# A change to a kernel

A Trainium2 kernel in Tile for eight cores. Each change is traced through the code before it is run; then its result is given, and at the end why.

## The reference

~~~python
import jax, jax.numpy as jnp
from jax import lax
import numpy as np
D_MODEL = 1024
BATCH = 1
SEQ = 512
DEPTH = 2
N_MIXERS = 2
N_HEADS = 16
HEAD_DIM = D_MODEL // N_HEADS
ATTN_WIDTH = N_HEADS * HEAD_DIM
Q_BLOCK = 128
POOL_WINDOWS = (2, 4, 8, 16)
N_POOL_GROUPS = len(POOL_WINDOWS)
POOL_GROUP_DIM = D_MODEL // N_POOL_GROUPS
D_FF = ((8 * D_MODEL // 3 + 255) // 256) * 256
N_ATTN_LAYERS = (DEPTH + 1) // 2
N_POOL_LAYERS = DEPTH // 2
EPS = 1e-6
kernel_name = "stickbreak_pool_interleaved_trunk"
def rmsnorm(x, g):
    xf = x.astype(jnp.float32)
    y = xf * lax.rsqrt(jnp.mean(xf * xf, axis=-1, keepdims=True) + EPS)
    return (y * g.astype(jnp.float32)).astype(x.dtype)
def stick_breaking_attention(h, w_qkv, q_gain, k_gain, w_o):
    B, S, _ = h.shape
    qkv = jnp.einsum('bsd,de->bse', h, w_qkv).reshape(B, S, 3, N_HEADS, HEAD_DIM)
    q = rmsnorm(qkv[:, :, 0], q_gain).transpose(0, 2, 1, 3)
    k = rmsnorm(qkv[:, :, 1], k_gain).transpose(0, 2, 1, 3)
    v = qkv[:, :, 2].transpose(0, 2, 1, 3)
    scale = HEAD_DIM ** -0.5
    n_blocks = S // Q_BLOCK
    q_blocks = q.reshape(B, N_HEADS, n_blocks, Q_BLOCK, HEAD_DIM).transpose(2, 0, 1, 3, 4)
    key_pos = jnp.arange(S)
    def one_block(args):
        q_blk, blk_idx = args
        q_pos = blk_idx * Q_BLOCK + jnp.arange(Q_BLOCK)
        z = jnp.einsum('bhqd,bhkd->bhqk', q_blk, k).astype(jnp.float32) * scale
        mask = key_pos[None, :] < q_pos[:, None]
        log_1m = jnp.where(mask, jax.nn.log_sigmoid(-z), 0.0)
        tail = lax.cumsum(log_1m, axis=3, reverse=True) - log_1m
        a = jnp.where(mask, jnp.exp(jax.nn.log_sigmoid(z) + tail), 0.0)
        return jnp.einsum('bhqk,bhkd->bhqd', a.astype(v.dtype), v)
    o = lax.map(one_block, (q_blocks, jnp.arange(n_blocks)))
    o = o.transpose(1, 3, 0, 2, 4).reshape(B, S, ATTN_WIDTH)
    return jnp.einsum('bse,ed->bsd', o, w_o)
def multiscale_pool_mixer(h, w_grp, scale):
    B, S, D = h.shape
    hf = h.astype(jnp.float32).reshape(B, S, N_POOL_GROUPS, POOL_GROUP_DIM)
    csum = jnp.cumsum(hf, axis=1)
    pos = jnp.arange(S)
    pooled = []
    for g, w in enumerate(POOL_WINDOWS):
        cg = csum[:, :, g]
        lagged = jnp.pad(cg, ((0, 0), (w, 0), (0, 0)))[:, :S]
        count = jnp.minimum(pos + 1, w).astype(jnp.float32)[None, :, None]
        pooled.append((cg - lagged) / count - hf[:, :, g])
    p = jnp.stack(pooled, axis=2).astype(h.dtype)
    y = jnp.einsum('bsgc,gce->bsge', p, w_grp).reshape(B, S, D)
    return y * scale
def swiglu_ffn(h, w_gu, w_down):
    gu = jnp.einsum('bsd,df->bsf', h, w_gu)
    gate, up = gu[..., :D_FF], gu[..., D_FF:]
    return jnp.einsum('bsf,fd->bsd', jax.nn.silu(gate) * up, w_down)
def setup_float32(seed: int = 0) -> dict:
    key = jax.random.key(0)
    ks = jax.random.split(key, 12)
    f32 = jnp.float32
    x = jax.random.normal(ks[0], (BATCH, SEQ, D_MODEL), f32)
    mix_norm = 1.0 + 0.02 * jax.random.normal(ks[1], (DEPTH, D_MODEL), f32)
    ffn_norm = 1.0 + 0.02 * jax.random.normal(ks[2], (DEPTH, D_MODEL), f32)
    attn_w_qkv = jax.random.normal(ks[3], (N_ATTN_LAYERS, D_MODEL, 3 * ATTN_WIDTH), f32) * D_MODEL ** -0.5
    attn_q_norm = 1.0 + 0.02 * jax.random.normal(ks[4], (N_ATTN_LAYERS, HEAD_DIM), f32)
    attn_k_norm = 1.0 + 0.02 * jax.random.normal(ks[5], (N_ATTN_LAYERS, HEAD_DIM), f32)
    attn_w_o = jax.random.normal(ks[6], (N_ATTN_LAYERS, ATTN_WIDTH, D_MODEL), f32) * ATTN_WIDTH ** -0.5
    pool_w = jax.random.normal(ks[7], (N_POOL_LAYERS, N_POOL_GROUPS, POOL_GROUP_DIM, POOL_GROUP_DIM), f32) * POOL_GROUP_DIM ** -0.5
    pool_scale = 1.0 + 0.02 * jax.random.normal(ks[8], (N_POOL_LAYERS, D_MODEL), f32)
    ffn_w_gu = jax.random.normal(ks[9], (DEPTH, D_MODEL, 2 * D_FF), f32) * D_MODEL ** -0.5
    ffn_w_down = jax.random.normal(ks[10], (DEPTH, D_FF, D_MODEL), f32) * D_FF ** -0.5
    return {"x": x, "mix_norm": mix_norm, "ffn_norm": ffn_norm,
            "attn_w_qkv": attn_w_qkv, "attn_q_norm": attn_q_norm, "attn_k_norm": attn_k_norm,
            "attn_w_o": attn_w_o, "pool_w": pool_w, "pool_scale": pool_scale,
            "ffn_w_gu": ffn_w_gu, "ffn_w_down": ffn_w_down}
def reference_float32(x, mix_norm, ffn_norm, attn_w_qkv, attn_q_norm, attn_k_norm, attn_w_o,
              pool_w, pool_scale, ffn_w_gu, ffn_w_down):
    for i in range(DEPTH):
        j = i // N_MIXERS
        h = rmsnorm(x, mix_norm[i])
        if i % N_MIXERS == 0:
            x = x + stick_breaking_attention(h, attn_w_qkv[j], attn_q_norm[j], attn_k_norm[j], attn_w_o[j])
        else:
            x = x + multiscale_pool_mixer(h, pool_w[j], pool_scale[j])
        h = rmsnorm(x, ffn_norm[i])
        x = x + swiglu_ffn(h, ffn_w_gu[i], ffn_w_down[i])
    return x
_drawn_inputs = setup_float32
def setup_float32(seed=0):
    import zlib
    import numpy as np
    out = dict(_drawn_inputs(seed))
    spreads = {}
    factors = {'mix_norm': 2.856,
     'ffn_norm': 3.239,
     'attn_q_norm': 8.0,
     'attn_k_norm': 8.0,
     'pool_scale': 5.133}
    for name, (base, spread) in spreads.items():
        noise = np.random.default_rng([zlib.crc32(name.encode()), seed]).standard_normal(out[name].shape)
        drawn = base * np.exp(spread * noise) if base else spread * noise
        out[name] = __import__('jax').numpy.asarray(drawn.astype(out[name].dtype))
    for name, factor in factors.items():
        out[name] = (out[name] * factor).astype(out[name].dtype)
    return out
def setup_inputs():
    return {k: jnp.asarray(v).astype(jnp.bfloat16) for k, v in setup_float32(0).items()}
def reference(**inputs):
    out = reference_float32(**{k: v.astype(jnp.float32) for k, v in inputs.items()})
    return jax.tree.map(lambda v: v.astype(jnp.bfloat16), out)
~~~

## The kernel

This version passes the check below. Parts that the changes do not touch are left out, as marked.

~~~python
import numpy as np
import ml_dtypes
from concourse import mybir, bass
BF = mybir.dt.bfloat16
F16 = mybir.dt.float16
F32 = mybir.dt.float32
ALU = mybir.AluOpType
AF = mybir.ActivationFunctionType
GROUPS = [list(range(8))]
P = 128
D = 1024
S = 512
NC_ = 8
H = 2
T = S // H
OWN = T // NC_
HALO = 16
NB = OWN // 16 + 1
# ... lines 19 to 32 left out
def _bf_consts():
    ident = np.eye(128, dtype=np.float32)
    k = np.arange(128)
    upper = (k[:, None] > k[None, :]).astype(np.float32)
# ... lines 37 to 40 left out
    for b in range(2):
        m = np.zeros((128, 32), np.float32)
        m[:, 16 * b:16 * b + 16] = sel
        sel32.append(m)
    return np.concatenate([ident, upper, block, *masks, sel, *sel32], axis=1)
def _core_tables():
    rows = []
    for c in range(NC_):
        inv = []
        for h in range(H):
            t = h * T + c * OWN + np.arange(OWN)
            inv += [1.0 / np.minimum(t + 1, w) for w in (2, 8, 4, 16)]
        rows.append(np.concatenate(inv + [np.full(1, 0.0 if c == 0 else 1.0)]))
    return np.stack(rows).astype(np.float32)
def kernel(tc, ins, outs):
# ... lines 56 to 61 left out
    TW = tab_np.shape[1]
    tab_d = nc.inline_tensor(tab_np, name="core_tab")
    pid = nc.sync.partition_id()
    pid_a = nc.scalar.partition_id()
    ENG = mybir.EngineType
    with (
        tc.sbuf_pool(name="sb", bufs=1) as sb,
        tc.sbuf_pool(name="wk", bufs=2) as wk,
        tc.psum_pool(name="ps", bufs=1) as ps,
        tc.manual_schedule(engines={ENG.PE, ENG.Activation, ENG.DVE}),
    ):
        x_sb = wk.tile([P, 4, D], BF, name="x_sb", tag="big")
        for b in range(4):
            nc.sync.dma_start(out=x_sb[:, b, :], in_=x[0, b * 128:(b + 1) * 128, :])
        cst = sb.tile([P, W], BF, name="cst")
        nc.scalar.dma_start(out=cst[:, 0:128], in_=cst_d[:, 0:128])
        ident = cst[:, 0:128]
        upper = cst[:, 128:256]
        blk64 = cst[:, 256:384]
        msk = [cst[:, 384 + 64 * h:448 + 64 * h] for h in range(2)]
        sel = cst[:, 512:528]
        sel32 = [cst[:, 528 + 32 * b:560 + 32 * b] for b in range(2)]
        prm = sb.tile([44, P], BF, name="prm")
        nc.scalar.dma_start(out=prm[0:16, :], in_=ins["mix_norm"][:, :].rearrange("l (c p) -> (l c) p", p=P))
        nc.scalar.dma_start(out=prm[16:32, :], in_=ins["ffn_norm"][:, :].rearrange("l (c p) -> (l c) p", p=P))
        for r, name in ((32, "attn_q_norm"), (33, "attn_k_norm")):
            nc.gpsimd.dma_start(out=prm[r:r + 1, :].rearrange("o (i d) -> o i d", i=2), in_=ins[name][:, :].unsqueeze(1).broadcast_to([1, 2, 64]))
        nc.scalar.preload_act_table_set("natural_log_exp_and_others")
        wraw = wk.tile([P, 8, 384], BF, name="wraw", tag="big")
        wqkv = sb.tile([P, 8, 384], F16, name="wqkv")
        wsrc = ins["attn_w_qkv"][0].rearrange("(c p) e -> p c e", p=P)
        for i in range(3):
            nc.sync.dma_start(out=wraw[:, :, i * 128:(i + 1) * 128], in_=wsrc[:, :, bass.ds(pid * 128 + i * 1024, 128)])
            if i == 1:
                nc.sync.dma_start(out=cst[:, 128:W], in_=cst_d[:, 128:W])
        xres = [sb.tile([NB * 16, D], BF, name=f"xres{h}") for h in range(H)]
        tab = sb.tile([P, TW], F32, name="tab")
        nc.sync.dma_start(out=tab[:], in_=tab_d[bass.ds(pid, 1), :].broadcast_to([P, TW]))
        wo = sb.tile([P, D], BF, name="wo")
        nc.sync.dma_start(out=wo[:], in_=ins["attn_w_o"][0])
        for h in range(H):
            nc.sync.dma_start(out=xres[h][HALO:, :], in_=x[0, bass.ds(pid * OWN + h * T, OWN), :])
            if h == 0:
                prev = ((pid + 7) % 8) * OWN + (OWN - HALO)
            else:
                prev = pid * OWN + (h * T - HALO)
            nc.sync.dma_start(out=xres[h][0:HALO, :], in_=x[0, bass.ds(prev, HALO), :])
        wgu = [sb.tile([P, 8, 2 * FC], BF, name=f"wgu{l}") for l in range(2)]
        wdn = [sb.tile([P, 3, D], BF, name=f"wdn{l}") for l in range(2)]
        wp_raw = wk.tile([P, 8, 256], BF, name="wp_raw", tag="big")
        wp = sb.tile([P, 8, 256], F16, name="wp")
        psc = sb.tile([P, D], BF, name="psc")
        def load_ffn(l):
            src = ins["ffn_w_gu"][l].rearrange("(c p) f -> p c f", p=P)
            for g in range(2):
                for q in range(2):
                    nc.sync.dma_start(out=wgu[l][:, 4 * q:4 * q + 4, g * FC:(g + 1) * FC],
                                      in_=src[:, 4 * q:4 * q + 4, bass.ds(pid * FC + g * FF, FC)])
            nc.sync.dma_start(out=wdn[l][:, 0:2, :], in_=ins["ffn_w_down"][l, 0:256, :].rearrange("(k p) d -> p k d", p=P))
            nc.sync.dma_start(out=wdn[l][0:96, 2, :], in_=ins["ffn_w_down"][l, 256:352, :])
        load_ffn(0)
        nc.sync.dma_start(out=wp_raw[:], in_=ins["pool_w"][0].rearrange("g (k p) e -> p (g k) e", p=P))
        nc.sync.dma_start(out=psc[:], in_=ins["pool_scale"][:, :].broadcast_to([P, D]))
        load_ffn(1)
        ones = sb.tile([P, S], BF, name="ones")
        nc.vector.memset(ones[:], 1.0)
        oned = sb.tile([P, P], BF, name="oned")
        nc.vector.memset(oned[:], 1.0 / D)
        epst = sb.tile([P, 1], F32, name="epst")
        nc.vector.memset(epst[:], EPS)
        warm = ps.tile([P, S], F32, name="warm", tag="mm", bufs=6)
        for i in range(7):
            nc.tensor.matmul(warm[:], lhsT=ones[:, 0:128], rhs=ones[:], start=True, stop=True)
        def rsqrt_act(out, in_, bias=0.0):
            nc.scalar.activation(out, in_, AF.Ln, bias=bias)
            return nc.scalar.activation(out, out, AF.Exp, scale=-0.5)
        ss = sb.tile([P, 4], F32, name="ss")
        xT = sb.tile([P, 8, S], BF, name="xT")
        def load_block(b):
            junk = wk.tile([P, D], BF, name="junk")
            nc.scalar.activation(junk[:], x_sb[:, b, :], AF.Square, accum_out=ss[:, b:b + 1])
            t_ps = ps.tile([P, 8, P], BF, name="t_ps", tag="mm", bufs=6)
# ... lines 144 to 161 stand in the diff
                cs = slice(i * 128, (i + 1) * 128)
                eng.tensor_scalar(wqkv[:, c, cs], wraw[:, c, cs], gmix[0][:, c:c + 1], None, op0=ALU.mult)
        ms = sb.tile([P, 4], F32, name="ms")
        rx = sb.tile([P, 4], F32, name="rx")
        epsb = sb.tile([P, 4, P], BF, name="epsb")
# ... lines 167 to 181 stand in the diff
            for c in cs:
                nc.tensor.matmul(pq[i][:], lhsT=wqkv[:, c, i * 128:(i + 1) * 128], rhs=xT[:, c, :], start=c == 0, stop=c == 7)
        def mean_sq(i):
            nc.tensor.matmul(pm_[i][:], lhsT=blk64, rhs=sqq[i][:], start=True, stop=False, skip_group_check=True)
            for b in range(4):
                nc.tensor.matmul(pm_[i][:, b * 128:(b + 1) * 128], lhsT=epsb[:, b, :], rhs=ident, start=False, stop=b == 3, skip_group_check=True)
        pv = ps.tile([P, 4, 128], F32, name="pv", tag="mm", bufs=6)
        def proj_v(b):
            for c in range(8):
                nc.tensor.matmul(pv[:, b, :], lhsT=xT[:, c, b * 128:(b + 1) * 128], rhs=wqkv[:, c, 256:384],
                                 start=b == 0 and c == 0, stop=b == 3 and c == 7, skip_group_check=True)
        proj(0, range(8))
        nc.scalar.activation(sqq[0][:], pq[0][:], AF.Square)
# ... lines 195 to 214 stand in the diff
        shared = [t[:] for e in recv for t in e] + [t[:] for e in hall for t in e] + [t[:] for t in oall]
        with tc.collective(replica_groups=GROUPS, shared_outs=shared, sems=14 * H) as cc:
            sem = iter(cc.sems)
            def exchange(out, in_, **kw):
# ... lines 219 to 226 stand in the diff
                else:
                    nc.scalar.activation(out, in_, AF.Copy)
            def new_padded(name, k, h):
                t = sb.tile([P, k, 128 * (NB - 1) + HALO], BF, name=f"{name}{h}")
                return t
            def block_cols(t, k, rows, b):
                if b == 0:
                    return t[0:rows, k, 128 * (NB - 2):128 * (NB - 1)]
                if b == NB - 1:
                    return t[0:rows, k, 128 * (NB - 2) + HALO:]
                return t[0:rows, k, 128 * (b - 1):128 * b]
            OFF = [0, 256, 448, 576]
# ... lines 239 to 300 stand in the diff
                if prev is None:
                    nc.vector.memset(pad, 0.0)
                else:
                    nc.vector.tensor_copy(pad, prev[:, :, 128 * (NB - 1):])
            WB = NB * 16
            xr_bank = [ps.tile([P, 512], F32, name=f"xr{h}") for h in range(H)]
            xr = [t[:, 0:8 * WB].rearrange("p (c t) -> p c t", c=8) for t in xr_bank]
            def start_residual(h):
                for c in range(8):
                    nc.tensor.matmul(xr[h][:, c, :], lhsT=xres[h][:, c * 128:(c + 1) * 128], rhs=ident[0:WB, 0:WB],
                                     start=c == 0, stop=False, skip_group_check=True)
            def fold(e, h, b):
                for c in range(8):
                    nc.tensor.matmul(xr[h][:, c, 16 * b:16 * b + 16], lhsT=recv[e][h][:, b, c * 128:(c + 1) * 128], rhs=sel,
                                     start=False, stop=False, skip_group_check=True)
            def mean_square(h, sq, w, slot):
                pm = xr_bank[h][:, 8 * WB + slot:8 * WB + slot + w]
                for c in range(8):
                    nc.tensor.matmul(pm, lhsT=oned[:], rhs=sq[:, c, :], start=False, stop=c == 7, skip_group_check=True)
                return pm
            def rsqrt_dve(pm, w):
                y = wk.tile([P, w], F32, name=f"y{w}")
                xx = wk.tile([P, w], F32, name=f"xx{w}")
                t = wk.tile([P, w], F32, name=f"t{w}")
                e_ = wk.tile([P, w], F32, name=f"e{w}")
                nc.vector.tensor_scalar(xx[:], pm, EPS, None, op0=ALU.add)
                nc.vector.tensor_scalar(y[:].bitcast(I32), xx[:].bitcast(I32), -0.5, RSQRT_MAGIC, op0=ALU.mult, op1=ALU.add)
                nc.vector.tensor_tensor(t[:], y[:], y[:], op=ALU.mult)
                nc.vector.tensor_tensor(e_[:], t[:], xx[:], op=ALU.mult)
                nc.vector.scalar_tensor_tensor(t[:], e_[:], -4.2, e_[:], op0=ALU.add, op1=ALU.mult)
                nc.vector.scalar_tensor_tensor(t[:], t[:], 7.0, e_[:], op0=ALU.add, op1=ALU.mult)
                nc.vector.scalar_tensor_tensor(y[:], t[:], -7.0, y[:], op0=ALU.add, op1=ALU.mult)
                return y
            def bcols(g, w):
                return g.unsqueeze(2).broadcast_to([P, 8, w])
            def brows(r, w):
                return r.unsqueeze(1).broadcast_to([P, 8, w])
            def gather(e, h, xg, r):
                hn = sb.tile([P, 8, OWN], BF, name=f"hn{e}{h}")
                for k in range(2):
                    ks = slice(4 * k, 4 * k + 4)
                    nc.vector.tensor_tensor(hn[:, ks], xg[:, ks], r[:].unsqueeze(1).broadcast_to([P, 4, OWN]), op=ALU.mult)
                    exchange(hall[e][h][:, k], hn[:, ks], repeat="R p c t -> S p R c t")
            acts = {}
            def ffn(l, h):
                act = acts[l, h] = new_padded(f"act{l}_", 3, h)
                pgs = [ps.tile([P, 2, T], F32, name="pg", tag="mm", bufs=6) for _ in FT]
                for k in range(2):
# ... lines 349 to 354 stand in the diff
                        if k == 1:
                            si = wk.tile([P, T], BF, name="si")
                            nc.scalar.activation(si[0:fn], pg[0:fn, 0, :], AF.Silu)
                            sv = si.rearrange("p (s b j) -> p b s j", s=8, b=NB - 1)
                            uv = pg[:, 1, :].rearrange("p (s b j) -> p b s j", s=8, b=NB - 1)
# ... lines 360 to 368 stand in the diff
                    for ms_ in ((0, 1), (2,)):
                        for c, pd in enumerate(pds):
                            for m in ms_:
# ... lines 372 to 380 stand in the diff
                    if prev is None:
                        nc.vector.memset(pad, 0.0)
                    else:
                        nc.vector.tensor_copy(pad, prev[0:rows, ks, 128 * (NB - 1):])
            def after_attention(h):
# ... lines 386 to 412 stand in the diff
                wb = wk.tile([P, 8, WB], F32, name="wb", bufs=1)
                sm = wk.tile([P, 2, 2, 2 * OWN], F32, name="sm", bufs=1)
                inv = tab[:, h * 4 * OWN:(h + 1) * 4 * OWN].rearrange("p (q g t) -> p q g t", q=2, g=2)
                cur, d = hp, 1
                for g in range(4):
                    nxt = (wa, wb)[g % 2]
# ... lines 419 to 424 stand in the diff
                            gg = q + 2 * i
                            nc.vector.tensor_tensor(sm[:, i, q, :].rearrange("p (k t) -> p k t", k=2), nxt[:, 2 * gg:2 * gg + 2, HALO:],
# ... lines 427 to 433 stand in the diff
                            nc.tensor.matmul(xr[h][:, 2 * g + ec, HALO:], lhsT=wp[:, 2 * g + k, ec * 128:(ec + 1) * 128], rhs=pp[:, 2 * g + k, :],
                                             start=False, stop=False, skip_group_check=True)
                sq = wk.tile([P, 8, OWN], BF, name="sq")
# ... lines 437 to 459 stand in the diff
                    evac(c2, ot[:, cs], pf[:])
# ... lines 461 to 529 stand in the diff
~~~

## The check

Each version is built for the chip and then run in the instruction-level simulator with its race detector on. The run must end, and the outputs must be finite and agree with the reference within bounds. A version can fail by a data race, a semaphore race, a deadlock, NaN or inf, wrong values, a read of memory that it has not written, or a refusal by the build. The simulator fills memory that was never written with NaN and refuses most reads of bytes that still belong to an earlier tile. Tile gives a tile its slot at its first write; tiles of one tag take their slots in the order in which the code first writes them, while other ready work may be reordered; a deadlock over slots is found when the kernel is built.

## Change 1, to the kernel above

~~~diff
--- before.py
+++ after.py
@@ -144,18 +144,20 @@
             for c in range(8):
                 nc.tensor.transpose(t_ps[:, c, :], x_sb[:, b, c * 128:(c + 1) * 128], ident)
             nc.vector.tensor_copy(xT[:, :, b * 128:(b + 1) * 128], t_ps[:])
-        for b in range(3):
+        for b in range(2):
             load_block(b)
+        load_block(2)
         prm_ps = ps.tile([P, 44], BF, name="prm_ps", tag="mm", bufs=6)
         nc.tensor.transpose(prm_ps[:, 0:34], prm[0:34, :], ident[0:34, 0:34])
         prc = sb.tile([P, 34], F32, name="prc")
+        nc.vector.tensor_copy(prc[:], prm_ps[:, 0:34])
         load_block(3)
-        nc.vector.tensor_copy(prc[:], prm_ps[:, 0:34])
         gmix = [prc[:, 8 * l:8 * l + 8] for l in range(2)]
         gsc = sb.tile([P, 32], F32, name="gsc")
         gmix1s = gsc[:, 8:16]
         gffns = [gsc[:, 16 + 8 * l:24 + 8 * l] for l in range(2)]
-        qg = sb.tile([P, 1], F32, name="qg")
+        qg = sb.tile([P, 2], F32, name="qg")
+        nc.vector.memset(qg[:], 0.0)
         kg = prc[:, 33:34]
         def scale_w(eng, i):
             for c in range(8):
@@ -167,15 +169,18 @@
         scale_w(nc.vector, 0)
         nc.vector.tensor_scalar(ms[:], ss[:], 1.0 / D, EPS, op0=ALU.mult, op1=ALU.add)
         rsqrt_act(rx[:], ms[:])
-        nc.vector.tensor_scalar(qg[:], prc[:, 32:33], 0.125, None, op0=ALU.mult)
+        for hd in range(2):
+            r = slice(64 * hd, 64 * hd + 64)
+            nc.vector.tensor_scalar(qg[r, hd:hd + 1], prc[r, 32:33], 0.125, None, op0=ALU.mult)
         for b in range(4):
             nc.gpsimd.tensor_scalar(epsb[:, b, :], ones[:, 0:128], ms[:, b:b + 1], EPS, op0=ALU.mult, op1=ALU.mult)
         scale_w(nc.vector, 1)
-        scale_w(nc.gpsimd, 2)
+        scale_w(nc.vector, 2)
         nc.gpsimd.tensor_scalar(gsc[:], prc[:, 0:32], RS_LEAD, None, op0=ALU.mult)
         pq = [ps.tile([P, S], F32, name="pq", tag="mm", bufs=6) for _ in range(2)]
         pm_ = [ps.tile([P, S], F32, name="pm", tag="mm", bufs=6) for _ in range(2)]
-        qkT = [sb.tile([P, S], F16, name=f"qkT{i}") for i in range(2)]
+        qT = [sb.tile([P, S], F16, name=f"qT{i}") for i in range(2)]
+        kT = sb.tile([P, S], F16, name="kT")
         sqq = [wk.tile([P, S], BF, name="sqq") for i in range(2)]
         rq = [wk.tile([P, S], F32, name="rq") for i in range(2)]
         def proj(i, cs):
@@ -195,20 +200,21 @@
         proj(1, range(0, 4))
         mean_sq(0)
         rsqrt_act(rq[0][:], pm_[0][:])
-        nc.vector.scalar_tensor_tensor(qkT[0][:], pq[0][:], qg[:], rq[0][:], op0=ALU.mult, op1=ALU.mult)
+        for hd in range(2):
+            nc.vector.scalar_tensor_tensor(qT[hd][:], pq[0][:], qg[:, hd:hd + 1], rq[0][:], op0=ALU.mult, op1=ALU.mult)
         proj(1, range(4, 8))
         nc.scalar.activation(sqq[1][:], pq[1][:], AF.Square)
         proj_v(0)
         mean_sq(1)
         rsqrt_act(rq[1][:], pm_[1][:])
-        nc.vector.scalar_tensor_tensor(qkT[1][:], pq[1][:], kg, rq[1][:], op0=ALU.mult, op1=ALU.mult)
+        nc.vector.scalar_tensor_tensor(kT[:], pq[1][:], kg, rq[1][:], op0=ALU.mult, op1=ALU.mult)
         for b in range(1, 4):
             proj_v(b)
-        qT, kT = qkT
         v_sb = sb.tile([P, 4, 128], BF, name="v_sb")
-        for b in range(4):
-            nc.vector.tensor_scalar(v_sb[:, b, :], pv[:, b, :], rx[:, b:b + 1], None, op0=ALU.mult)
-        nc.vector.tensor_scalar(xres[0][0:HALO, :], xres[0][0:HALO, :], tab[0:HALO, TW - 1:TW], None, op0=ALU.mult)
+        def evac_v():
+            for b in range(4):
+                nc.vector.tensor_scalar(v_sb[:, b, :], pv[:, b, :], rx[:, b:b + 1], None, op0=ALU.mult)
+            nc.vector.tensor_scalar(xres[0][0:HALO, :], xres[0][0:HALO, :], tab[0:HALO, TW - 1:TW], None, op0=ALU.mult)
         recv = [[sb.tile([P, NB if e < 2 else NB - 1, D], BF, name=f"recv{e}{h}") for h in range(H)] for e in range(3)]
         hall = [[sb.tile([P, 2, NC_, 4, OWN], BF, name=f"hall{e}{h}") for h in range(H)] for e in range(2)]
         oall = [sb.tile([P, 2, 2, 512], BF, name=f"oall{h}") for h in range(H)]
@@ -219,8 +225,11 @@
                 s = next(sem)
                 inc = cc.remote_dma_broadcast_einops(out, in_, remote_sem=s, **kw)
                 cc.wait_inc(s, inc, acquire=[out])
+            clock = [0.0]
+            arrival = {}
             def scatter(e, h, b, src):
                 exchange(recv[e][h][:, b, :], src, rearrange="R (S j) c -> S (R j) c", sizes=dict(S=8))
+                arrival[e, h, b] = clock[0] + 2.1
             def evac(i, out, in_):
                 if i % 2 == 0:
                     nc.vector.tensor_copy(out, in_)
@@ -239,62 +248,65 @@
             NQ = [256, 192, 128, 64]
             def mask(t, h):
                 for o, st in ((0, 256), (448, 128)):
-                    v = t[:, :, o:o + 64 + st].rearrange("p h (i q) -> p h i q", q=64)[:, :, ::st // 64, :]
-                    nc.vector.tensor_tensor(v, v, msk[h].unsqueeze(1).unsqueeze(1).broadcast_to([P, 2, 2, 64]), op=ALU.mult)
-            def attention(h):
-                a_sb = wk.tile([P, 2, 640], BF, name="a_sb")
-                sp = wk.tile([P, 2, 640], BF, name="sp")
-                zz = []
+                    v = t[:, o:o + 64 + st].rearrange("p (i q) -> p i q", q=64)[:, ::st // 64, :]
+                    nc.vector.tensor_tensor(v, v, msk[h].unsqueeze(1).broadcast_to([P, 2, 64]), op=ALU.mult)
+            class Att:
+                pass
+            def att_z(h):
+                t = Att()
+                t.a = wk.tile([P, 2, 640], BF, name="a_sb")
+                t.sp = wk.tile([P, 2, 640], BF, name="sp")
+                z1 = ps.tile([P, 2, 192], F32, name="z1", tag="mm", bufs=6)
+                t.z = []
                 for hd in range(2):
-                    r = slice(64 * hd, 64 * hd + 64)
                     z0 = ps.tile([P, 448], F32, name="z0", tag="mm", bufs=6)
-                    z1 = ps.tile([P, 192], F32, name="z1", tag="mm", bufs=6)
-                    zz.append((z0, z1))
-                    qv = qT[r, :].rearrange("p (b q) -> p b q", b=4)
+                    t.z.append((z0[:], z1[:, hd, :]))
+                    qv = qT[hd].rearrange("p (b q) -> p b q", b=4)
                     for i in range(4):
-                        zt, o = (z0, OFF[i]) if i < 2 else (z1, OFF[i] - 448)
-                        nc.tensor.matmul(zt[:, o:o + NQ[i]], lhsT=kT[r, i * 128:(i + 1) * 128],
-                                         rhs=qv[:, i:4, 64 * h:64 * h + 64], start=i % 2 == 0, stop=i % 2 == 1, skip_group_check=True)
-                for hd in range(2):
-                    for zt, o, w in ((zz[hd][0], 0, 448), (zz[hd][1], 448, 192)):
-                        nc.scalar.activation(sp[:, hd, o:o + w], zt[:], AF.Softplus)
-                for hd in range(2):
-                    for zt in zz[hd]:
-                        nc.scalar.activation(zt[:], zt[:], AF.Softplus, scale=-1.0)
+                        zt, o = (t.z[hd][0], OFF[i]) if i < 2 else (t.z[hd][1], OFF[i] - 448)
+                        nc.tensor.matmul(zt[:, o:o + NQ[i]], lhsT=kT[:, i * 128:(i + 1) * 128], rhs=qv[:, i:4, 64 * h:64 * h + 64],
+                                         start=i == 0 or (i == 2 and hd == 0), stop=i % 2 == 1, skip_group_check=True)
+                return t
+            def att_softplus(t, h, hd):
+                parts = ((t.z[hd][0], 0, 448), (t.z[hd][1], 448, 192))
+                for zt, o, w in parts:
+                    nc.scalar.activation(t.sp[:, hd, o:o + w], zt, AF.Softplus)
+                mask(t.sp[:, hd], h)
+                for zt, o, w in parts:
+                    nc.scalar.activation(zt, zt, AF.Softplus, scale=-1.0)
+            def exp_table():
                 nc.scalar.preload_act_table_set("natural_log_exp_and_others")
-                mask(sp, h)
-                return a_sb, sp, zz
-            def attention2(h, st, prev):
-                a_sb, sp, zz = st
-                for hd in range(2):
-                    for i in range(4):
-                        zt, o = (zz[hd][0], OFF[i]) if i < 2 else (zz[hd][1], OFF[i] - 448)
-                        nc.tensor.matmul(zt[:, o:o + NQ[i]], lhsT=upper, rhs=sp[:, hd, OFF[i]:OFF[i] + NQ[i]],
-                                         start=False, stop=i == 3, skip_group_check=True)
-                        for k in range(i + 1, 4):
-                            nc.tensor.matmul(zt[:, o + NQ[i] - NQ[k]:o + NQ[i]], lhsT=ones[:, 0:128], rhs=sp[:, hd, OFF[k]:OFF[k] + NQ[k]],
-                                             start=False, stop=k == 3, skip_group_check=True)
-                    nc.scalar.activation(a_sb[:, hd, 0:448], zz[hd][0][:], AF.Exp, scale=-1.0)
-                    nc.scalar.activation(a_sb[:, hd, 448:640], zz[hd][1][:], AF.Exp, scale=-1.0)
-                mask(a_sb, h)
+            def att_tail(t, hd):
+                for i in range(4):
+                    zt, o = (t.z[hd][0], OFF[i]) if i < 2 else (t.z[hd][1], OFF[i] - 448)
+                    nc.tensor.matmul(zt[:, o:o + NQ[i]], lhsT=upper, rhs=t.sp[:, hd, OFF[i]:OFF[i] + NQ[i]],
+                                     start=False, stop=i == 3, skip_group_check=True)
+                    for k in range(i + 1, 4):
+                        nc.tensor.matmul(zt[:, o + NQ[i] - NQ[k]:o + NQ[i]], lhsT=ones[:, 0:128], rhs=t.sp[:, hd, OFF[k]:OFF[k] + NQ[k]],
+                                         start=False, stop=k == 3, skip_group_check=True)
+            def att_exp(t, h, hd):
+                nc.scalar.activation(t.a[:, hd, 0:448], t.z[hd][0], AF.Exp, scale=-1.0)
+                nc.scalar.activation(t.a[:, hd, 448:640], t.z[hd][1], AF.Exp, scale=-1.0)
+                mask(t.a[:, hd], h)
+            def att_av(t, h, prev):
                 po = ps.tile([P, 256], F32, name="po", tag="mm", bufs=6)
                 for hd in range(2):
                     for i in range(4):
                         nc.tensor.matmul(po[64 * hd:64 * hd + 64, 256 - NQ[i]:256], lhsT=v_sb[:, i, 64 * hd:64 * hd + 64],
-                                         rhs=a_sb[:, hd, OFF[i]:OFF[i] + NQ[i]], start=i == 0, stop=i == 3, skip_group_check=True)
+                                         rhs=t.a[:, hd, OFF[i]:OFF[i] + NQ[i]], start=i == 0, stop=i == 3, skip_group_check=True)
                 ot = new_padded("oT", 1, h)
                 pov = po.rearrange("p (k s b j) -> p b s j k", k=4, s=8, b=2)
                 for b in range(2):
                     dst = block_cols(ot, 0, P, b + 1).rearrange("p (s j k) -> p s j k", s=8, j=4)
-                    (nc.vector.tensor_copy if b else nc.scalar.copy)(dst, pov[:, b])
+                    nc.vector.tensor_copy(dst, pov[:, b])
                 fill_pad(ot, prev)
                 return ot
-            def attn_out(h, ot, b):
+            def attn_out(h, ot, b, engs):
                 part = wk.tile([P, D], BF, name="part", bufs=4)
                 for c in range(2):
                     pd = ps.tile([P, 512], F32, name="pd", tag="mm", bufs=6)
                     nc.tensor.matmul(pd[:], lhsT=block_cols(ot, 0, P, b), rhs=wo[:, c * 512:(c + 1) * 512], start=True, stop=True)
-                    evac(c, part[:, c * 512:(c + 1) * 512], pd[:])
+                    evac(engs[c], part[:, c * 512:(c + 1) * 512], pd[:])
                 scatter(0, h, b, part[:])
             def fill_pad(t, prev):
                 pad = t[:, :, 128 * (NB - 2):128 * (NB - 2) + HALO]
@@ -349,6 +361,8 @@
                     for m, (f0, fn) in enumerate(FT):
                         pg = pgs[m]
                         for g in range(2):
+                            if g:
+                                yield 0.53
                             for c in range(4):
                                 nc.tensor.matmul(pg[0:fn, g, :], lhsT=wgu[l][:, 4 * k + c, g * FC + f0:g * FC + f0 + fn], rhs=hall[l][h][:, k, :, c, :],
                                                  start=g == 0 and k == 0 and c == 0, stop=g == 1 and k == 1 and c == 3, skip_group_check=True)
@@ -360,9 +374,10 @@
                             for b in range(1, NB):
                                 dst = block_cols(act, m, fn, b).rearrange("p (s j) -> p s j", s=8)
                                 nc.vector.tensor_tensor(dst, sv[0:fn, b - 1], uv[0:fn, b - 1], op=ALU.mult)
-                        yield 1.05
+                        yield 0.53
                 if l == 0:
                     fill_pad_rows(act, acts.get((l, h - 1)))
+                last = 0 if l == 0 else 2
                 for b in ((1, 2, 0) if l == 0 else (1, 2)):
                     part = wk.tile([P, D], BF, name="part", bufs=4)
                     pds = [ps.tile([P, 512], F32, name="pd", tag="mm", bufs=6) for _ in range(2)]
@@ -372,9 +387,10 @@
                                 fn = FT[m][1]
                                 nc.tensor.matmul(pd[:], lhsT=block_cols(act, m, fn, b), rhs=wdn[l][0:fn, m, c * 512:(c + 1) * 512], start=m == 0, stop=m == 2)
                             if m == 2:
-                                evac(c, part[:, c * 512:(c + 1) * 512], pd[:])
+                                evac(c if b == last else 1, part[:, c * 512:(c + 1) * 512], pd[:])
+                    clock[0] += 1.6
                     scatter(l + 1, h, b if l == 0 else b - 1, part[:])
-                    yield 1.6
+                    yield 0.0
             def fill_pad_rows(t, prev):
                 for rows, ks in ((P, slice(0, 2)), (96, slice(2, 3))):
                     pad = t[0:rows, ks, 128 * (NB - 2):128 * (NB - 2) + HALO]
@@ -386,27 +402,36 @@
                 sq = wk.tile([P, 8, OWN], BF, name="sq")
                 xg = wk.tile([P, 8, OWN], F32, name="xg")
                 for b in (1, 2):
+                    yield arrival[0, h, b]
                     cs = slice(16 * b, 16 * b + 16)
                     fold(0, h, b)
                     nc.scalar.activation(sq[:, :, 16 * b - 16:16 * b], xr[h][:, :, cs], AF.Square)
                     nc.vector.tensor_tensor(xg[:, :, 16 * b - 16:16 * b], xr[h][:, :, cs], bcols(gffns[0], 16), op=ALU.mult)
-                    yield 0.2, 0.5
+                    clock[0] += 0.2
+                yield clock[0] + 0.35
                 pm = mean_square(h, sq, OWN, 0)
+                clock[0] += 0.2
                 gather(0, h, xg, rsqrt_dve(pm, OWN))
-                yield 0.2, 0.1
+                yield clock[0] + 1.0
                 fold(0, h, 0)
-                yield 0.2, 3.0
+                clock[0] += 0.2
+                yield clock[0] + 2.2
             x3s = {}
             def pool_layer(h):
                 sq = wk.tile([P, 8, WB], BF, name="sqp")
                 xg = wk.tile([P, 8, WB], F32, name="xgp")
                 for b in (1, 2, 0):
+                    yield arrival[1, h, b]
                     cs = slice(16 * b, 16 * b + 16)
                     fold(1, h, b)
                     nc.scalar.activation(sq[:, :, cs], xr[h][:, :, cs], AF.Square)
                     nc.vector.tensor_tensor(xg[:, :, cs], xr[h][:, :, cs], bcols(gmix1s, 16), op=ALU.mult)
-                    yield 0.2, (1.4 if b else 0.5)
-                r = rsqrt_dve(mean_square(h, sq, WB, OWN), WB)
+                    clock[0] += 0.2
+                yield clock[0] + 0.35
+                pm = mean_square(h, sq, WB, OWN)
+                clock[0] += 0.2
+                r = rsqrt_dve(pm, WB)
+                yield clock[0] + 1.6
                 hp = wk.tile([P, 8, WB], F32, name="hp")
                 nc.vector.tensor_tensor(hp[:], xg[:], brows(r[:], WB), op=ALU.mult)
                 wa = wk.tile([P, 8, WB], F32, name="wa", bufs=1)
@@ -419,6 +444,8 @@
                     a = WINDOWS[g] - 1
                     nc.vector.tensor_tensor(nxt[:, 2 * g:, a:], cur[:, 2 * g:, a:], cur[:, 2 * g:, a - d:WB - d], op=ALU.add)
                     cur, d = nxt, WINDOWS[g]
+                    if g == 1:
+                        yield clock[0] + 1.5
                     if g >= 2:
                         q = g - 2
                         for i in range(2):
@@ -427,7 +454,7 @@
                                                     inv[:, q, i, :].unsqueeze(1).broadcast_to([P, 2, OWN]), op=ALU.mult)
                 pp = wk.tile([P, 8, OWN], BF, name="pp")
                 nc.vector.tensor_tensor(pp[:], sm.rearrange("p i q (k t) -> p (i q k) t", k=2), hp[:, :, HALO:], op=ALU.subtract)
-                yield 0.2, 5.2
+                yield clock[0] + 1.6
                 for g in range(4):
                     for ec in range(2):
                         for k in range(2):
@@ -437,23 +464,29 @@
                 xg = wk.tile([P, 8, OWN], F32, name="xg")
                 nc.scalar.activation(sq[:], xr[h][:, :, HALO:], AF.Square)
                 nc.vector.tensor_tensor(xg[:], xr[h][:, :, HALO:], bcols(gffns[1], OWN), op=ALU.mult)
-                yield 0.5, 0.6
-                gather(1, h, xg, rsqrt_dve(mean_square(h, sq, OWN, OWN + WB), OWN))
+                clock[0] += 0.45
+                yield clock[0] + 0.5
+                pm = mean_square(h, sq, OWN, OWN + WB)
+                clock[0] += 0.2
+                gather(1, h, xg, rsqrt_dve(pm, OWN))
+                yield clock[0] + 2.0
                 x3b = sb.tile([P, 8, OWN], BF, name=f"x3b_{h}")
                 nc.vector.tensor_copy(x3b[:], xr[h][:, :, HALO:])
                 x3s[h] = x3b
-                yield 0.2, 4.0
+                yield clock[0] + 1.2
             def finish(h):
+                yield clock[0] + 1.0
                 ot = sb.tile([OWN, D], BF, name=f"ofin{h}")
                 pfs = [ps.tile([OWN, 512], F32, name="pf", tag="mm", bufs=6) for _ in range(2)]
                 for c2, pf in enumerate(pfs):
                     for i in range(4):
                         nc.tensor.matmul(pf[:, i * 128:(i + 1) * 128], lhsT=x3s[h][:, 4 * c2 + i, :], rhs=ident, start=i == 0, stop=False, skip_group_check=True)
+                clock[0] += 0.5
                 for b in range(2):
+                    yield arrival[2, h, b]
                     for c2, pf in enumerate(pfs):
                         nc.tensor.matmul(pf[:], lhsT=sel32[b], rhs=recv[2][h][:, b, c2 * 512:(c2 + 1) * 512], start=False, stop=b == 1, skip_group_check=True)
-                    if b == 0:
-                        yield 1.0, 1.4
+                    clock[0] += 0.5
                 dst = outs[0][0, h * T:(h + 1) * T, :].rearrange("(r b j) c -> b r j c", r=8, b=2)
                 for c2, pf in enumerate(pfs):
                     cs = slice(c2 * 512, (c2 + 1) * 512)
@@ -461,69 +494,80 @@
                     exchange(oall[h][:, c2], ot[:, cs], repeat="R (b j) c -> S (R j) b c", sizes=dict(b=2))
                     for b in range(2):
                         nc.sync.dma_start(out=dst[b][:, :, cs], in_=oall[h][:, c2, b, :])
-                yield 0.6, 0.0
-            clock = [0.0]
+                yield clock[0]
+            def attention_b(t):
+                for hd in range(2):
+                    yield clock[0] + (1.6 if hd else 0.0)
+                    att_tail(t, hd)
+                    clock[0] += 1.05
+                exp_table()
+                for hd in range(2):
+                    att_exp(t, 1, hd)
+                yield clock[0] + 3.0
+                ot = att_av(t, 1, ots[0])
+                clock[0] += 0.5
+                for b in (1, 2, 0):
+                    yield clock[0] + (0.6 if b == 1 else 0.3)
+                    attn_out(1, ot, b, (0, 1))
+                    clock[0] += 0.5
+                yield from after_attention(1)
             chains = []
             def step(ch):
                 clock[0] = max(clock[0], ch[0])
                 try:
-                    dur, delay = next(ch[1])
-                    clock[0] += dur
-                    ch[0] = clock[0] + delay
+                    ch[0] = next(ch[1])
                 except StopIteration:
                     chains.remove(ch)
             def poll():
                 while any(ch[0] <= clock[0] for ch in chains):
-                    step(next(ch for ch in chains if ch[0] <= clock[0]))
-            def launch(gen, delay):
-                ch = [clock[0] + delay, gen]
+                    step(min((ch for ch in chains if ch[0] <= clock[0]), key=lambda ch: ch[0]))
+            def launch(gen):
+                ch = [clock[0], gen]
                 chains.append(ch)
                 return ch
             def drain(ch):
                 while ch in chains:
                     step(min(chains, key=lambda c: c[0]))
-            def run(bulk, start_chain=None, at=0, delay=0.0):
+            def run(bulk, then, at):
                 made = None
                 for n, dur in enumerate(bulk):
                     clock[0] += dur
-                    if start_chain is not None and n == at:
-                        made = launch(start_chain, delay)
+                    if n == at:
+                        made = launch(then)
                     poll()
                 return made
-            def attn_b(st):
-                yield 0.0, 0.0
-                ot = attention2(1, st, ots[0])
-                yield 1.5, 3.5
-                for b in (1, 2, 0):
-                    attn_out(1, ot, b)
-                    yield 0.6, 0.3
+            t0 = att_z(0)
             for h in range(H):
                 start_residual(h)
-            ots = []
-            st = attention(0)
-            ots.append(attention2(0, st, None))
+            for hd in range(2):
+                att_softplus(t0, 0, hd)
+            evac_v()
+            exp_table()
+            for hd in range(2):
+                att_tail(t0, hd)
+                att_exp(t0, 0, hd)
+            ots = [att_av(t0, 0, None)]
+            clock[0] = 100.0
             for b in (1, 2, 0):
-                attn_out(0, ots[0], b)
-            st = attention(1)
-            chA = launch(after_attention(0), 0.0)
-            step(chA)
-            step(chA)
-            step(chA)
-            ot1 = attention2(1, st, ots[0])
-            step(chA)
-            for b in (1, 2, 0):
-                attn_out(1, ot1, b)
+                attn_out(0, ots[0], b, (0, 1) if b else (0, 0))
+                clock[0] += 0.5
+            t1 = att_z(1)
+            chA = launch(after_attention(0))
+            for _ in range(4):
+                step(chA)
+            for hd in range(2):
+                att_softplus(t1, 1, hd)
             for k in range(2):
                 nc.vector.tensor_tensor(wp.rearrange("p (g k) e -> p g k e", k=2)[:, :, k, :], wp_raw.rearrange("p (g k) e -> p g k e", k=2)[:, :, k, :],
                                         psc.rearrange("p (g e) -> p g e", g=4), op=ALU.mult)
-            drain(chA)
-            chB = launch(after_attention(1), 2.5)
-            pA = run(ffn(0, 0), pool_layer(0), 6, 2.3)
+            clock[0] += 1.6
+            chB = launch(attention_b(t1))
+            pA = run(ffn(0, 0), pool_layer(0), 12)
             drain(chB)
-            pB = run(ffn(0, 1), pool_layer(1), 6, 2.3)
+            pB = run(ffn(0, 1), pool_layer(1), 12)
             drain(pA)
-            fA = run(ffn(1, 0), finish(0), 6, 2.3)
+            run(ffn(1, 0), finish(0), 13)
             drain(pB)
-            fB = run(ffn(1, 1), finish(1), 6, 2.3)
+            run(ffn(1, 1), finish(1), 13)
             while chains:
                 step(min(chains, key=lambda c: c[0]))
~~~

### Trace

1. Hunks in order.
   - `load_block(2)` split out; the `prc` copy moves ahead of `load_block(3)`; `qg` becomes `[P, 2]` with a memset.
   - `qg` filled per head on partition halves; `scale_w` for i=2 moves to DVE; `qT` becomes two full tiles, plus `kT`.
   - The `v_sb` copies and the scaling of `xres[0][0:HALO, :]` move into a function `evac_v`.
   - `clock` and `arrival` appear earlier; `scatter` records a time.
   - Attention is split into `att_z`, `att_softplus`, `att_tail`, `att_exp`, `att_av`; `z1` becomes one PSUM tile for both heads (tag "mm").
   - `ffn`, `after_attention`, `pool_layer` and `finish` yield absolute times; the driver at the end is reordered.

2. `qg`: `memset(qg[:], 0.0)` writes all 128x2. Then rows 0-63 of column 0 and rows 64-127 of column 1 get gain/8. `qT[hd] = pq*qg[:, hd]*rq`, so the other head's 64 rows are exact zeros. `lhsT=kT[:, ...]` with K=128 then gives only head hd's dot product. In and out of the half-tile operation start on the same partition, 0 or 64. This closes.

3. Does sharing `z1` break accumulation? `[2,192]` fp32 is 1536 B, inside one 2 KiB bank. Flag: `start=i == 0 or (i == 2 and hd == 0)`. For hd=0, i=2 clears the bank's bits and writes columns 0-127; i=3 writes 128-191. For hd=1, i=2 has no start, finds clear bits at columns 192-319 and overwrites. The PSUM page of the Trainium skill gives this very rule: one `first_mm`, later groups on disjoint columns overwrite. ScalarE's in-place softplus leaves the bits set, so `att_tail` with `start=False` adds. Sound.

4. `mask`: for o=0, st=256, columns 0-319 form i=5 groups of 64 and step 4 picks 0-63 and 256-319. For o=448, st=128, i=3 and step 2 picks 448-511 and 576-639. These are the four diagonal blocks at `OFF`, as before.

5. Slots of "mm" (6; the two `xr` banks make 8). At `att_z(0)`, in program order, pq and pm have had their last reads; `pv` still waits for `evac_v`. Live: pv + z0 + z1 + z0 = 4. During `ffn(0, 0)`: three pg + three z = 6, exactly full. Is a seventh written before one is freed? In the simulated driver the next tile is `po`, in `att_av`, after both `att_exp` calls, which are the last reads of z. The later `pd` pairs come after that. Every needed release stands earlier in program order, so no slot cycle.

6. Can `arrival` be read before it is set? Take C as the clock at `chB`'s launch. n=0: C+0.53; chA's fold adds 0.2 and tail 0 adds 1.05, giving 1.78; tail 1 is due 3.38, runs at 3.90, and ends 4.95. `po` is due 7.95, runs at 8.13, and ends 8.63. n=11: 9.16. Block b=1 scatters at 10.76 (arrival 12.86), then n=12 launches the pool chain. That poll runs one `attn_out`, reaching 11.26, below 12.86. n=13 sets `arrival[1,0,2]` at 12.86 before polling. n=14 sets b=0 before its poll as well. `finish` starts at n=13, after both l=1 scatters. No missing key.

7. Semaphores: per h, 3 + 2 + 3 + 2 + 2 + 2 = 14 exchanges, which matches `sems=14 * H`.

8. Are gathers ahead of their readers? `chA` has four steps: arrivals b=1 and b=2, +0.35, then past `gather(0, 0)`. `ffn(0, 0)` follows. `drain(chB)` precedes `ffn(0, 1)`, `drain(pA)` precedes `ffn(1, 0)`, `drain(pB)` precedes `ffn(1, 1)`. `fold(0, 0, 0)` runs in the first poll, long before `pool_layer(0)`. This closes.

9. The moved block. Before, `nc.vector.tensor_scalar(xres[0][0:HALO, :], ..., tab[0:HALO, TW - 1:TW], ...)` ran ahead of everything in the collective. Now it sits in `evac_v`. The driver reads:
   `t0 = att_z(0)`, `for h in range(H): start_residual(h)`, the two `att_softplus` calls, `evac_v()`.
   Who reads `xres[0]`? `start_residual(0)`: `matmul(xr[h][:, c, :], lhsT=xres[h][:, c * 128:...], rhs=ident[0:WB, 0:WB])`, all 48 rows, halo included. Does the scaling still come first? No: the read is traced first and the write becomes a write-after-read, which Tile orders after the matmul. There is no race and no NaN, since the DMA has filled the rows.

10. What the scaling did. The table's last column is `0.0 if c == 0 else 1.0`. On core 0, h=0, `prev = ((0 + 7) % 8) * 32 + 16 = 240`, so the halo holds tokens 240-255, which stand in for positions before the sequence and must be zero. After the change `xr[0][:, c, 0:16]` on core 0 keeps those tokens. Other cores multiply by 1 and are unaffected.

11. Does a later line zero it? The incoming folds for b=0 carry zeros there on core 0 (`memset(pad, 0.0)` when `prev is None`), which add nothing and remove nothing. In `pool_layer(0)`, `hp = xg * r` over all 48 columns has no mask; a zero halo would give zero, this one gives normalised rows of ordinary size. The window sums run from `cur[:, 2 * g:, a - d:WB - d]`, so columns 16-30 pull in halo columns. Token 0 in the w=16 group becomes (h0 + 15 foreign rows)/1 - h0. No other printed line uses column `TW - 1`. `evac_v`'s own scaling now has no reader left.

12. Size: with `mix_norm` near 2.86, fifteen foreign rows sum to about 11 per element where the correct p at token 0 is 0. `pool_scale` near 5.1 carries that to tens, in a trunk of comparable magnitude. Tokens 0 to 14 are wrong in the pool groups whose windows reach the halo, and the second FFN spreads the error over all their columns.

13. Weighing: the slot, semaphore, PSUM-bit and chain checks closed. The misplaced halo scaling is certain on every schedule, since PE and DVE follow program order and Tile keeps the dependency. Forecast: the run ends with finite outputs, and the first tokens disagree with the reference by far more than rounding.

Verdict before the run: it gives wrong values (chance of passing: 4 in 100).

### Result

The version gave wrong values.

~~~text
AssertionError: relative error 1.282818e-01 > 2e-2
assert 0.1282817671813515 < 0.02
~~~

## Trying a fix

Steps 9 and 10 found this fault. The relative error 1.282818e-01 against the bound 2e-2 fits core 0 keeping tokens 240-255 in its first halo. A repair has to scale `xres[0][0:HALO, :]` ahead of `start_residual(0)`, leaving the `v_sb` copies deferred in `evac_v`.

~~~diff
--- before.py
+++ after.py
@@ -212,8 +212,8 @@
             proj_v(b)
         v_sb = sb.tile([P, 4, 128], BF, name="v_sb")
+        nc.vector.tensor_scalar(xres[0][0:HALO, :], xres[0][0:HALO, :], tab[0:HALO, TW - 1:TW], None, op0=ALU.mult)
         def evac_v():
             for b in range(4):
                 nc.vector.tensor_scalar(v_sb[:, b, :], pv[:, b, :], rx[:, b:b + 1], None, op0=ALU.mult)
-            nc.vector.tensor_scalar(xres[0][0:HALO, :], xres[0][0:HALO, :], tab[0:HALO, TW - 1:TW], None, op0=ALU.mult)
         recv = [[sb.tile([P, NB if e < 2 else NB - 1, D], BF, name=f"recv{e}{h}") for h in range(H)] for e in range(3)]
         hall = [[sb.tile([P, 2, NC_, 4, OWN], BF, name=f"hall{e}{h}") for h in range(H)] for e in range(2)]
~~~

The scaling is again traced before the residual matmuls, so Tile makes them wait for the zeroed halo on core 0. It needs only the `xres[0]` and `tab` loads, both issued earlier, and takes no PSUM slot, so it adds no wait cycle. The remaining risk is a second value error in the new attention code hidden under this one; the zero-padded heads and the shared `z1` bank read as sound, so the risk is small. Chance of passing: 93 in 100.

The patched version passed the check.

The run confirms that the halo scaling was the fault in the check; the patched version was not run on a chip. The patch cures it, because `start_residual(0)` again reads a zeroed halo on core 0. It gives up only the deferral of that one line, which again stands ahead of the attention masks on DVE; `evac_v` keeps the `v_sb` copies. `xres[1]` needs no such line: its halo holds real earlier tokens.

## Why change 1 failed

Program order decides which value a matmul sees: Tile orders a write traced after a read behind that read, and so cannot supply the value that the read needed. The rule comes from the tracking of dependencies, and the code supplies the two places. Before the change the scaling was a statement traced ahead of the whole collective, so `start_residual` depended on it. A chip executing the changed order would compute the same wrong rows.

The trace in hindsight. The forecast was right. Step 9 decided it by setting the moved write beside the driver's order, and steps 10 and 11 followed it to core 0.

Step 1 is false where it counts `ffn` among the functions that yield absolute times: `ffn` yields durations, `yield 0.53` and `yield 0.0`, which `run` adds to the clock with `clock[0] += dur`. Of the four functions it names, only `after_attention`, `pool_layer` and `finish` yield times. Step 6 uses the durations correctly, so the slip changes nothing in the forecast.

Step 5 holds: at `att_z(0)` the tiles `prm_ps`, `t_ps`, pq and pm are done, which leaves four live, and three pg with three z during `ffn(0, 0)` recount to six.

Recounted and sound: 1536 B for `z1`, 14 exchanges per h, 240 for `prev`, clock values 8.63 and 12.86 in step 6. Step 12's sizes are estimates; the result confirms only that the error exceeds the bound, and the share of each token was not run. The patched version, which differs from the failing one in the place of this line alone, settles the slot, PSUM and chain doubts for the simulator.

To carry over. When a statement is moved into a function, find the call and check that every reader that needs its result, here `start_residual(0)` through `lhsT=xres[h]`, is still traced after it.
